# A change to a kernel

A Trainium2 kernel in Tile for eight cores. Each change is traced through the code before it is run; then its result is given, and at the end why.

## The inputs

From the reference program:

~~~python
D_MODEL = 1024
BATCH = 1
SEQ = 2048
DEPTH = 1
HEAD_DIM = 64
ATT_GROUPS = ((128, 1), (512, 4), (2048, 16))
HEADS_PER_GROUP = 4
N_ATT_HEADS = HEADS_PER_GROUP * len(ATT_GROUPS)
ATT_WIDTH = N_ATT_HEADS * HEAD_DIM
ATT_MERGED = HEADS_PER_GROUP * HEAD_DIM
BLK = 128
POOL_WINDOWS = (2, 4, 8, 16)
POOL_GROUP_WIDTH = 3 * D_MODEL // 16
POOL_WIDTH = POOL_GROUP_WIDTH * len(POOL_WINDOWS)
D_FF = 4 * D_MODEL
N_IN = 3 * ATT_WIDTH + POOL_WIDTH + 2 * D_MODEL
NORM_EPS = 1e-6
ALIBI_MAX_BIAS = 8.0
kernel_name = "hybrid_dilated_attn_pool_gated_block"
_drawn_inputs = setup_float32
def setup_float32(seed: int = 0) -> dict:
    key = jax.random.key(0)
    ks = jax.random.split(key, 12)
    f32 = jnp.float32
    def nrm(k, shape, fan_in):
        return jax.random.normal(k, shape, f32) * (fan_in ** -0.5)
    def gain(k, shape):
        return 1.0 + 0.02 * jax.random.normal(k, shape, f32)
    return {
        "x": jax.random.normal(ks[0], (BATCH, SEQ, D_MODEL), f32),
        "norm_mix_g": gain(ks[1], (DEPTH, D_MODEL)),
        "w_in": nrm(ks[2], (DEPTH, D_MODEL, N_IN), D_MODEL),
        "w_att_out": nrm(ks[3], (DEPTH, ATT_MERGED, D_MODEL), ATT_MERGED),
        "w_pool_grp": nrm(ks[4], (DEPTH, len(POOL_WINDOWS), POOL_GROUP_WIDTH, POOL_GROUP_WIDTH),
                          POOL_GROUP_WIDTH),
        "pool_scale": 1.0 + 0.1 * jax.random.normal(ks[5], (DEPTH, POOL_WIDTH), f32),
        "w_pool_out": nrm(ks[6], (DEPTH, POOL_WIDTH, D_MODEL), POOL_WIDTH),
        "w_out": nrm(ks[7], (DEPTH, D_MODEL, D_MODEL), D_MODEL),
        "norm_mlp_g": gain(ks[8], (DEPTH, D_MODEL)),
        "w_mlp_in": nrm(ks[9], (DEPTH, D_MODEL, D_FF), D_MODEL),
        "w_mlp_out": nrm(ks[10], (DEPTH, D_FF, D_MODEL), D_FF),
        "norm_final_g": gain(ks[11], (D_MODEL,)),
    }
def setup_float32(seed=0):
    import zlib
    import numpy as np
    out = dict(_drawn_inputs(seed))
    spreads = {}
    factors = {'norm_mix_g': 4.755, 'norm_mlp_g': 9.392, 'norm_final_g': 8.002}
    for name, (base, spread) in spreads.items():
        noise = np.random.default_rng([zlib.crc32(name.encode()), seed]).standard_normal(out[name].shape)
        drawn = base * np.exp(spread * noise) if base else spread * noise
        out[name] = __import__('jax').numpy.asarray(drawn.astype(out[name].dtype))
    for name, factor in factors.items():
        out[name] = (out[name] * factor).astype(out[name].dtype)
    return out
def setup_inputs():
    return {k: jnp.asarray(v).astype(jnp.bfloat16) for k, v in setup_float32(0).items()}
~~~

## The kernel

This version passes the check below. Lines that stand in the diff are not repeated here, as marked.

~~~python
from contextlib import ExitStack
import numpy as np
import concourse.bass as bass
import concourse.tile as tile
from concourse import mybir
from concourse.kernels.custom_comms.operand import get_peer_info
from concourse.libnrt import ArmIdentity
BF = mybir.dt.bfloat16
F16 = mybir.dt.float16
F32 = mybir.dt.float32
AF = mybir.ActivationFunctionType
ALU = mybir.AluOpType
ET = mybir.EngineType
GROUPS = [list(range(8))]
NEG = -1.0e30
EPS = 1e-6
NODE = 128
ARMS = [ArmIdentity(k, n=NODE) for k in range(NODE)]
ADDR = {a.logical: a.pa for a in ARMS}
def _rank(arm):
    return arm.logical % 8
def _peer(arm, r):
    return get_peer_info(arm.pa, ADDR[arm.logical - _rank(arm) + r])
def _inc_from(arm, r):
    return bin(get_peer_info(ADDR[arm.logical - _rank(arm) + r], arm.pa).peer_dma_mask).count("1")
def input_shard_spec():
    return {}
def _slope(h):
    return 2.0 ** (-8.0 * (h + 1.0) / 12.0)
def _base_table():
    out = np.full((8, 2, 128, 832), NEG, np.float32)
    p = np.arange(128)
    l, a, rh = p % 16, (p // 16) % 4, p // 64
    for c in range(8):
        for t in range(2):
            rho = 2 * t + rh
            iq = 16 * l + 4 * a + rho
            k = np.arange(384)
            st = 128 + iq[:, None] - k[None]
            ok = (st >= 0) & (st <= 128) & (256 * c - 128 + k[None] >= 0)
            out[c, t, :, :384] = np.where(ok, -st, NEG)
            for a2 in range(2):
                lk = np.arange(128)
                st = 16 * c + l[:, None] - lk[None]
                ok = (st >= 0) & ((a % 2) == a2)[:, None]
                out[c, t, :, 384 + 128 * a2 : 512 + 128 * a2] = np.where(ok, -st, NEG)
            lk = 64 * c - 128 + np.arange(192)
            st = (64 * c + 4 * l + a)[:, None] - lk[None]
            ok = (st >= 0) & (st <= 128) & (lk[None] >= 0)
            out[c, t, :, 640:832] = np.where(ok, -st, NEG)
    return out
def _pool_table():
    rc = np.zeros((8, 128, 6, 16), np.float32)
    for mt in range(6):
        for p in range(128):
            w = (2, 4, 8, 16)[(mt * 128 + p) // 192]
            for c in range(8):
                tt = 256 * c + np.arange(16)
                rc[c, p, mt] = 1.0 / np.minimum(tt + 1, w)
    return rc
def _np_bf(x):
    import ml_dtypes
    return x.astype(ml_dtypes.bfloat16)
def kernel(tc, ins, outs):
    with ExitStack() as ctx:
        _body(ctx, tc, ins, outs)
def _body(ctx, tc, ins, outs):
    nc = tc.nc
    x = ins["x"]
    w_in = ins["w_in"]
    out = outs[0]
    PSUM = bass.MemoryType.PSUM
    base_d = nc.inline_tensor(_np_bf(_base_table()), name="base_tab")
    rc_d = nc.inline_tensor(_pool_table(), name="rc_tab")
    hm = np.ones((8, 16, 1), np.float32)
    hm[0] = 0.0
# ... lines 77 to 86 stand in the diff
    act = ctx.enter_context(tc.tile_pool(name="act", bufs=1))
    small = ctx.enter_context(tc.tile_pool(name="small", bufs=4))
    rot = ctx.enter_context(tc.tile_pool(name="rot", bufs=2))
    biasp = ctx.enter_context(tc.tile_pool(name="biasp", bufs=4))
    ov = ctx.enter_context(tc.tile_pool(name="ov", bufs=1))
    ps_mm = ctx.enter_context(tc.tile_pool(name="ps_mm", bufs=2, space=PSUM))
    ps_s = ctx.enter_context(tc.tile_pool(name="ps_s", bufs=2, space=PSUM))
    ps_t = ctx.enter_context(tc.tile_pool(name="ps_t", bufs=1, space=PSUM))
    ps_o = ctx.enter_context(tc.tile_pool(name="ps_o", bufs=1, space=PSUM))
    KB = 1024
    _o = [0]
    def ovt(name, shape, dt, size, at=None):
        off = _o[0] if at is None else at
        tl = ov.tile(shape, dt, name=name, offset=off)
        if at is None:
            _o[0] += size
        return tl
    pooled = ovt("pooled", [128, 6, 256], BF, 3 * KB)
    mixT = ovt("mixT", [128, 6, 256], BF, 3 * KB)
    thp = ovt("thp", [128, 8, 256], F16, 4 * KB)
    pzr = [ovt(f"pz{i}", [128, 272], F32, 1088) for i in range(3)]
    psr = [ovt(f"ps{i}", [128, 272], F32, 1088) for i in range(2)]
    assert _o[0] <= 16 * KB
# ... lines 110 to 123 stand in the diff
    xh = const.tile([16, 1024], BF, name="xh")
    ident = const.tile([128, 128], BF, name="ident")
    grow = const.tile([22, 128], BF, name="grow")
    hmask = const.tile([16, 1], F32, name="hmask")
    nc.scalar.dma_start(out=ident[:], in_=id_d[:])
    nc.scalar.dma_start(out=grow[0:8, :], in_=ins["norm_mix_g"][0].rearrange("(k p) -> k p", p=128))
    nc.scalar.dma_start(out=grow[8:16, :], in_=ins["norm_mlp_g"][0].rearrange("(k p) -> k p", p=128))
    nc.scalar.dma_start(out=grow[16:22, :], in_=ins["pool_scale"][0].rearrange("(k p) -> k p", p=128))
    nc.scalar.dma_start(out=hmask[:], in_=hm_d[pid])
    QC, KC, VC, PC, GA, GP = 0, 768, 1536, 2304, 3072, 4096
    win_v = w_in[0].rearrange("(k p) n -> p k n", p=128)
# ... lines 135 to 224 stand in the diff
    junk = act.tile([128, 1024], BF, name="junk")
    uT = act.tile([128, 8, 272], BF, name="uT")
    pg = ps_o.tile([128, 512], F32, tag="o")
    pgv = pg[:].bitcast(BF)
    nc.tensor.transpose(pgv[:, 0:22], grow[:], ident[:22, :22])
    gT = const.tile([128, 22], F32, name="gT")
    nc.vector.tensor_copy(out=gT[:], in_=pgv[:, 0:22])
    scl = const.tile([128, 6], F32, name="scl")
    nc.vector.tensor_scalar_mul(scl[:], gT[:, 16:22], 0.5)
    xT = []
    for k0 in range(0, 8, 3):
        if k0 < 6:
            pt = ps_mm.tile([128, 512], F32, tag="mm")
        else:
            pt = ps_t.tile([128, 512], F32, tag="pT")
        xT.append(pt[:].bitcast(BF)[:, 0:816].rearrange("p (k n) -> p k n", k=3))
    for t in range(2):
        for kt in range(8):
            nc.tensor.transpose(
                xT[kt // 3][:, kt % 3, 16 + 128 * t : 144 + 128 * t], xt[t][:, kt * 128 : kt * 128 + 128], ident[:]
            )
    for kt in range(8):
        nc.tensor.transpose(xT[kt // 3][:, kt % 3, 0:16], xh[:, kt * 128 : kt * 128 + 128], ident[:16, :16])
    rb = ps_o.tile([128, 512], F32, tag="o")
    for i, (src, n, c0) in enumerate([(xt[0], 128, 16), (xt[1], 128, 144), (xh, 16, 0)]):
        ss = small.tile([n, 1], F32, tag="ss")
        nc.scalar.activation(out=junk[:n, :], in_=src[:], func=AF.Square, accum_out=ss[:])
        r = rstd_of(ss[:], n)
        if n == 16:
            nc.vector.tensor_mul(r[:], r[:], hmask[:])
        dg = rot.tile([128, 128], F32, tag="dg")
        nc.vector.tensor_scalar_mul(dg[:n, :n], identf[:n, :n], r[:])
        nc.tensor.matmul(rb[:, c0 : c0 + n], lhsT=ones[:n, :], rhs=dg[:n, :n], start=True, stop=True, skip_group_check=True)
    rbc = act.tile([128, 272], F32, name="rbc")
    nc.vector.tensor_copy(out=rbc[:], in_=rb[:, 0:272])
    for kt in range(8):
        nc.vector.scalar_tensor_tensor(
            uT[:, kt, :], xT[kt // 3][:, kt % 3, :], gT[:, kt : kt + 1], rbc[:], op0=ALU.mult, op1=ALU.mult
        )
    def mmT(ps, w, c0, n0, nn):
        for kt in range(8):
# ... lines 266 to 275 stand in the diff
        for g, d, c0, c1 in ((0, 1, 0, 384), (2, 16, 384, 640), (1, 4, 640, 832)):
            nc.gpsimd.tensor_scalar(
                b[:, c0:c1], baset[:, t, c0:c1], _slope(4 * g + h) * d, 1.0, op0=ALU.mult, op1=ALU.mult
            )
        bias[(t, h)] = b
    sk = ps_s.tile([128, 1024], F32, tag="S")
    sv = ps_s.tile([128, 1024], F32, tag="S")
    psk = [sk[:, 0:256], sk[:, 512:768]]
    psv = [sv[:, 0:256], sv[:, 512:768]]
    for kt in range(8):
        for pr in range(2):
            nc.tensor.matmul(psk[pr], lhsT=wA[:, kt, pr * 128 : pr * 128 + 128], rhs=uT[:, kt, 16:272], start=kt == 0, stop=kt == 7)
# ... lines 288 to 301 stand in the diff
                    lhsT=uT[:, kt, 16 + tt * 128 : 144 + tt * 128],
                    rhs=w[:, kt, 256:512],
# ... lines 304 to 364 stand in the diff
            mmT(ps[:, pr * 256 : pr * 256 + 256], w, c0 + pr * 128, 16, 256)
        for pr in range(2):
            nc.scalar.mul(
                out=qT[g][:, pr, :].rearrange("p (r a l) -> p r a l", r=4, a=4),
                in_=ps[:, pr * 256 : pr * 256 + 256].rearrange("p (l a r) -> p r a l", a=4, r=4),
                mul=0.125,
            )
    WS = (2, 4, 8, 16)
    def pz(mt):
        w, c0 = (wE, 256 + mt * 128) if mt < 2 else (wF, (mt - 2) * 128)
        ps = ps_mm.tile([128, 512], F32, tag="mm")
        mmT(ps[:, 0:272], w, c0, 0, 272)
        zt = pzr[mt % 3]
        nc.scalar.copy(out=zt[:], in_=ps[:, 0:272])
        wlo, whi = WS[(mt * 128) // 192], WS[(mt * 128 + 64) // 192]
        a, b = psr
        nc.vector.tensor_add(a[:, 1:272], zt[:, 1:272], zt[:, 0:271])
        hold = {2: a}
        cur, oth, sh, lo = a, b, 2, 1
        while sh < whi:
            p0 = 64 if sh >= wlo else 0
            lo += sh
            nc.vector.tensor_add(oth[p0:128, lo:272], cur[p0:128, lo:272], cur[p0:128, lo - sh : 272 - sh])
            cur, oth = oth, cur
            sh *= 2
            hold[sh] = cur
        parts = ((0, 64, wlo), (64, 128, whi)) if wlo != whi else ((0, 128, wlo),)
        for p0, p1, wd in parts:
            c = hold[wd]
            nc.vector.scalar_tensor_tensor(
                pooled[p0:p1, mt, 16:256], c[p0:p1, 32:272], 1.0 / wd, zt[p0:p1, 32:272], op0=ALU.mult, op1=ALU.subtract
            )
            hd = small.tile([128, 16], F32, tag="hd")
            nc.vector.tensor_mul(hd[p0:p1, :], c[p0:p1, 16:32], rct[p0:p1, mt, :])
            nc.vector.tensor_sub(pooled[p0:p1, mt, 0:16], hd[p0:p1, :], zt[p0:p1, 16:32])
    tha = act.tile([128, 8, 256], F16, name="tha")
    mP = act.tile([128, 8, 256], F32, name="mP")
    def gate(ws, dst, m2):
        ps = ps_mm.tile([128, 512], F32, tag="mm")
        for mm in range(2):
            mt = m2 * 2 + mm
            mmT(ps[:, mm * 256 : mm * 256 + 256], ws[mt // 4], (mt % 4) * 128, 16, 256)
        nc.scalar.activation(
            out=dst[:, m2 * 2 : m2 * 2 + 2, :].rearrange("p a b -> p (a b)"), in_=ps[:], func=AF.Tanh, scale=0.5
        )
    blocks = []
    for mt in range(6):
        for j in range(3):
            kt = mt - 1 + j
            if kt < 0 or kt > 5 or kt // 3 != mt // 3:
                continue
            used = False
            for ko in (0, 64):
                for mo in (0, 64):
                    kc, mc = kt * 128 + ko, mt * 128 + mo
                    if kc // 192 == mc // 192:
                        used = True
                        nc.gpsimd.tensor_copy(
                            out=grp[ko : ko + 64, mt, j, mo : mo + 64],
                            in_=grpc[ko : ko + 64, kt, mc % 192 : mc % 192 + 64],
                        )
            if used:
                blocks.append((mt, j, kt))
    def grpmix():
        for mt in range(6):
            bl = [(j, kt) for (m, j, kt) in blocks if m == mt]
            ps = ps_mm.tile([128, 512], F32, tag="mm")
            for n, (j, kt) in enumerate(bl):
                nc.tensor.matmul(
                    ps[:, 0:256], lhsT=grp[:, mt, j, :], rhs=pooled[:, kt, :], start=n == 0, stop=n == len(bl) - 1
                )
            nc.vector.tensor_scalar_mul(mixT[:, mt, :], ps[:, 0:256], scl[:, mt : mt + 1])
    def poolout(m2):
        ps = ps_mm.tile([128, 512], F32, tag="mm")
        for mm in range(2):
            mt = m2 * 2 + mm
            for kt in range(6):
                nc.tensor.matmul(
                    ps[:, mm * 256 : mm * 256 + 256],
                    lhsT=wPO[mt // 4][:, kt, (mt % 4) * 128 : (mt % 4) * 128 + 128],
                    rhs=mixT[:, kt, :],
                    start=kt == 0,
                    stop=kt == 5,
                )
        sl = slice(m2 * 2, m2 * 2 + 2)
        nc.vector.scalar_tensor_tensor(
            mP[:, sl, :].rearrange("p a b -> p (a b)"),
            thp[:, sl, :].rearrange("p a b -> p (a b)"),
            1.0,
            ps[:],
            op0=ALU.add,
            op1=ALU.mult,
        )
    aT = act.tile([128, 2, 256], BF, name="aT")
    s2t, PTt, otile = {}, {}, {}
    def att_S(i):
        t, pr, hh = i // 4, (i // 2) % 2, i % 2
        b = 64 * hh
# ... lines 463 to 469 stand in the diff
                nc.tensor.matmul(
                    S[32 * j : 32 * j + 32, 512 + 128 * a2 : 640 + 128 * a2],
                    lhsT=qT[2][hs, pr, 128 * t + 32 * j : 128 * t + 32 * j + 32],
                    rhs=K2[hs, :, pr, :].rearrange("p r (l a q) -> p q a r l", a=4, q=4)[:, rho, a_],
                    tile_position=(b, 32 * j), **kw,
                )
# ... lines 476 to 484 stand in the diff
        s2 = rot.tile([128, 832], F32, tag="s2")
        mx = small.tile([128, 1], F32, tag="mx")
        nc.vector.tensor_tensor_reduce(
            out=s2[:], in0=S[:, 128:960], in1=bias[(t, h)][:], scale=1.0, scalar=-3.0e38,
            op0=ALU.add, op1=ALU.max, accum_out=mx[:],
        )
        nmx = small.tile([128, 1], F32, tag="nmx")
        nc.vector.tensor_scalar_mul(nmx[:], mx[:], -1.0)
        P = Pt[i % 2]
        sm = small.tile([128, 1], F32, tag="sm")
        nc.scalar.activation(out=P[:, 0:832], in_=s2[:], func=AF.Exp, bias=nmx[:], accum_out=sm[:])
        rs = small.tile([128, 1], F32, tag="rs")
        nc.vector.reciprocal(out=rs[:], in_=sm[:])
        nc.vector.tensor_scalar(P[:, 0:832], P[:, 0:832], rs[:], 0.5, op0=ALU.mult, op1=ALU.mult)
# ... lines 499 to 509 stand in the diff
        b = 64 * hh
        h = pr * 2 + hh
        hs = slice(b, b + 64)
        ch = slice(64 * h, 64 * h + 64)
        PT = PTt[i]
        if hh == 0:
            otile[0] = ps_o.tile([128, 512], F32, tag="o", name="o")
# ... lines 517 to 537 stand in the diff
                in_=o[:, 0:128].rearrange("p (r a l) -> p r a l", r=2, a=4),
            )
    mT = act.tile([128, 8, 256], BF, name="mergedT")
    h = [act.tile([128, 1024], F32, name=f"h{t}") for t in range(2)]
    mlT = act.tile([128, 8, 256], BF, name="mlT")
    hid = ov.tile([128, 32, 256], BF, name="hid", offset=0)
    def attout(m4, t):
        ts_ = slice(128 * t, 128 * t + 128)
        ps = ps_mm.tile([128, 512], F32, tag="mm")
        for mm in range(4):
            mt = m4 * 4 + mm
            for kt in range(2):
                nc.tensor.matmul(
                    ps[:, mm * 128 : mm * 128 + 128],
                    lhsT=wAO[:, kt, mt * 128 : mt * 128 + 128],
                    rhs=aT[:, kt, ts_],
                    start=kt == 0,
                    stop=kt == 1,
                )
        sl = slice(m4 * 4, m4 * 4 + 4)
        tmp = rot.tile([128, 4, 128], F32, tag="mtmp")
        nc.vector.scalar_tensor_tensor(
            tmp[:], tha[:, sl, ts_], 1.0, ps[:].rearrange("p (a b) -> p a b", a=4), op0=ALU.add, op1=ALU.mult
        )
        nc.vector.tensor_add(mT[:, sl, ts_], tmp[:], mP[:, sl, ts_])
    ssh = {}
    def wout(t, nh):
        ps = ps_mm.tile([128, 512], F32, tag="mm")
        for kt in range(8):
            nc.tensor.matmul(
                ps[:], lhsT=mT[:, kt, 128 * t : 128 * t + 128], rhs=wOUT[nh][:, kt, :], start=kt == 0, stop=kt == 7
            )
        sl = slice(512 * nh, 512 * nh + 512)
        nc.vector.tensor_add(h[t][:, sl], ps[:], xt[t][:, sl])
# ... lines 572 to 583 stand in the diff
            nc.vector.scalar_tensor_tensor(m[:, sl], h[t][:, sl], r[:], gmlp[:, sl], op0=ALU.mult, op1=ALU.mult)
            ptt = (ps_t if nh == 0 else ps_o).tile([128, 512], F32, tag="pT" if nh == 0 else "o", name="ptm")
            pt = ptt[:].bitcast(BF)[:, 0:512].rearrange("p (k n) -> p k n", k=4)
            for kk in range(4):
                nc.tensor.transpose(pt[:, kk, :], m[:, nh * 512 + kk * 128 : nh * 512 + kk * 128 + 128], ident[:])
            eng = nc.scalar.copy if nh == 0 else nc.vector.tensor_copy
            eng(out=mlT[:, nh * 4 : nh * 4 + 4, 128 * t : 128 * t + 128], in_=pt)
    def relu2(dst, ps, i, shape):
        rl = rot.tile([128, 512], BF, tag="rl")
        nc.scalar.activation(out=rl[:], in_=ps[:], func=AF.Relu)
        v = rl[:].rearrange("p (a b) -> p a b", a=shape)
        nc.vector.tensor_mul(dst, v, v)
    def mlp_in_t(i, t):
        ts_ = slice(128 * t, 128 * t + 128)
        ps = ps_mm.tile([128, 512], F32, tag="mm")
        for ff in range(4):
            for kt in range(8):
                nc.tensor.matmul(
                    ps[:, ff * 128 : ff * 128 + 128], lhsT=w1[i][:, kt, ff * 128 : ff * 128 + 128], rhs=mlT[:, kt, ts_],
                    start=kt == 0, stop=kt == 7,
                )
        relu2(hid[:, i * 4 : i * 4 + 4, ts_], ps, i, 4)
    def mlp_in(i):
        for f2 in range(2):
            ps = ps_mm.tile([128, 512], F32, tag="mm")
            for ff in range(2):
                fc = (f2 * 2 + ff) * 128
                for kt in range(8):
                    nc.tensor.matmul(
                        ps[:, ff * 256 : ff * 256 + 256], lhsT=w1[i][:, kt, fc : fc + 128], rhs=mlT[:, kt, :],
                        start=kt == 0, stop=kt == 7,
                    )
            f0 = i * 4 + f2 * 2
            relu2(hid[:, f0 : f0 + 2, :], ps, f2, 2)
    qproj(0, wD, 0)
    qproj(1, wD, 256)
# ... lines 620 to 636 stand in the diff
        if i + 1 < 8:
            if i + 1 >= 4:
                make_bias(1, i + 1 - 4)
            att_S(i + 1)
        for f in fills[i]:
            f()
        att_T(i)
        if i > 0:
            att_PV(i - 1)
    att_PV(7)
    attout(0, 0)
    attout(1, 0)
    attout(0, 1)
    attout(1, 1)
    wout(0, 0)
    wout(0, 1)
    wout(1, 0)
    mlnorm(0)
    wout(1, 1)
    mlp_in_t(0, 0)
    mlp_in_t(1, 0)
    mlnorm(1)
    mlp_in_t(0, 1)
    mlp_in_t(1, 1)
    for i in range(2, 8):
        mlp_in(i)
    every = [ov.tile([128, 8, 1024], BF, name=f"every{t}", offset=(16 + 16 * t) * KB) for t in range(2)]
    accs, ssfs = {}, {}
    def mlp_out(t, nh):
        if nh == 0:
            accs[t] = ps_s.tile([128, 1024], F32, tag="S", name="acc")
            ssfs[t] = small.tile([128, 2], F32, tag=f"ssf{t}", name="ssf")
        acc, ss = accs[t], ssfs[t]
        sl = slice(512 * nh, 512 * nh + 512)
        for kt in range(32):
            nc.tensor.matmul(
                acc[:, sl], lhsT=hid[:, kt, 128 * t : 128 * t + 128], rhs=w2[4 * nh + kt // 8][:, kt % 8, :],
                start=kt == 0, stop=kt == 31,
            )
# ... lines 676 to 682 stand in the diff
        recv = cc.sems[t]
        for arm in tc.SwitchCoreId([ET.Pool], n=NODE):
            rank = _rank(arm)
            to = _peer(arm, 0)
            if rank:
                cc.remote_dma(
                    every[t][:, rank, :], y[:], remote_sem=recv, pid=to.peer_pid, routing_id=to.peer_routing_id,
                    dma_engine_mask=to.peer_dma_mask,
                )
            else:
                cc.wait_entry_barrier(synchronizes=[every[t][:]])
                nc.gpsimd.dma_start(out=ov_[:, 0, :], in_=y[:])
                cc.wait_inc(recv, sum(_inc_from(arm, r) for r in range(1, 8)), acquire=[every[t][:]])
                nc.gpsimd.dma_start(out=ov_[:, 1:8, :], in_=every[t][:, 1:8, :])
    with tc.collective(
        replica_groups=GROUPS, shared_outs=[e[:] for e in every], sems=2, alternate_barrier_sems=True
    ) as cc:
        mlp_out(0, 0)
        mlp_out(1, 0)
        mlp_out(0, 1)
        finish(0, cc)
        mlp_out(1, 1)
        finish(1, cc)
~~~

## The check

Each version is built for the chip and then run in the instruction-level simulator with its race detector on. The run must end, and the outputs must be finite and agree with the reference within bounds. A version can fail by a data race, a semaphore race, a deadlock, NaN or inf, wrong values, a read of memory that it has not written, or a refusal by the build. The simulator fills memory that was never written with NaN and refuses most reads of bytes that still belong to an earlier tile. Tile gives a tile its slot at its first write; tiles of one tag take their slots in the order in which the code first writes them, while other ready work may be reordered; a deadlock over slots is found when the kernel is built.

## Change 1, to the kernel above

~~~diff
--- before.py
+++ after.py
@@ -77,10 +77,6 @@
     hm_d = nc.inline_tensor(hm, name="halo_mask")
     id_d = nc.inline_tensor(_np_bf(np.eye(128, dtype=np.float32)), name="ident_tab")
     pid = nc.partition_id()
-    k1_all = nc.dram_tensor("k1_all", [8, 128, 512], BF)
-    k0_all = nc.dram_tensor("k0_all", [8, 128, 512], BF)
-    v0_all = nc.dram_tensor("v0_all", [8, 2, 128, 256], BF)
-    v1_all = nc.dram_tensor("v1_all", [8, 2, 128, 256], BF)
     v2_all = nc.dram_tensor("v2_all", [8, 2, 128, 256], BF)
     const = ctx.enter_context(tc.tile_pool(name="const", bufs=1))
     wpool = ctx.enter_context(tc.tile_pool(name="wpool", bufs=6))
@@ -110,14 +106,22 @@
     _o[0] = 16 * KB
     K2 = ovt("K2", [128, 8, 2, 256], BF, 8 * KB)
     V2 = ovt("V2", [128, 16, 256], BF, 8 * KB)
-    V1a = ovt("V1a", [128, 4, 256], BF, 2 * KB)
-    V1b = ovt("V1b", [128, 4, 256], BF, 2 * KB)
-    K1 = ovt("K1", [128, 2, 3, 256], BF, 3 * KB)
-    K0 = ovt("K0", [128, 2, 384], BF, 1536)
-    V0h = ovt("V0h", [128, 256], BF, 512)
-    kown = [ovt(f"kown{g}", [128, 2, 256], BF, KB) for g in range(3)]
-    vown = [ovt(f"vown{g}", [128, 2, 256], BF, KB) for g in range(3)]
+    KV1 = ovt("KV1", [128, 3, 1024], BF, 6 * KB)
+    KV0h = ovt("KV0h", [128, 512], BF, KB)
+    kv0s = ovt("kv0s", [128, 512], BF, KB)
+    K0 = ovt("K0", [128, 2, 256], BF, KB)
+    V0 = ovt("V0", [128, 256], BF, 512)
+    kown2 = ovt("kown2", [128, 2, 256], BF, KB)
+    vown2 = ovt("vown2", [128, 2, 256], BF, KB)
     qT = [ovt(f"qT{g}", [128, 2, 256], BF, KB) for g in range(3)]
+    assert _o[0] <= 48 * KB
+    def hold(dma, ready):
+        tc.add_manual_dep(
+            dma.ins,
+            ready.ins.name,
+            mybir.DependencyInfo(mybir.DependencyClass.Sync, mybir.DependencyReason.DATA),
+            reason="exchange first",
+        )
     order = tc.manual_schedule(engines={ET.PE, ET.SP, ET.Pool})
     ctx.enter_context(order)
     xt = [const.tile([128, 1024], BF, name=f"xt{t}") for t in range(2)]
@@ -135,90 +139,35 @@
     def wtile():
         return wpool.tile([128, 8, 512], BF, tag="w", name="wt")
     def ld(wt, o, c0, n):
-        nc.sync.dma_start(out=wt[:, :, o : o + n], in_=win_v[:, :, c0 : c0 + n])
-    wA, wB, wC = wtile(), wtile(), wtile()
-    ld(wA, 0, KC + 512, 256)
+        return nc.sync.dma_start(out=wt[:, :, o : o + n], in_=win_v[:, :, c0 : c0 + n])
+    wA, wB, wC, wD = wtile(), wtile(), wtile(), wtile()
     for t in range(2):
         nc.sync.dma_start(out=xt[t][:], in_=x[0, bass.ds(pid * 256 + t * 128, 128), :])
     nc.sync.dma_start(out=xh[:], in_=x[0, bass.ds(((pid + 7) % 8) * 256 + 240, 16), :])
+    ld(wA, 0, KC + 512, 256)
     ld(wA, 256, VC + 512, 256)
     ld(wB, 0, KC + 256, 256)
     ld(wB, 256, VC + 256, 256)
     ld(wC, 0, KC, 256)
     ld(wC, 256, VC, 256)
-    wD, wE, wF = wtile(), wtile(), wtile()
     ld(wD, 0, QC, 512)
-    ld(wE, 0, QC + 512, 256)
-    ld(wE, 256, PC, 256)
-    ld(wF, 0, PC + 256, 512)
-    grpc = const.tile([128, 6, 192], BF, name="grpc")
-    wg = ins["w_pool_grp"][0]
-    for p0, p1, kt, g, r0 in ((0, 128, 0, 0, 0), (0, 64, 1, 0, 128), (64, 128, 1, 1, 0), (0, 128, 2, 1, 64)):
-        nc.sync.dma_start(
-            out=grpc[p0:p1, kt : kt + 4 : 3, :],
-            in_=wg[g : g + 3 : 2, r0 : r0 + p1 - p0, :].rearrange("g r c -> r g c"),
-        )
-    wG = [wtile() for _ in range(2)]
-    for i in range(2):
-        ld(wG[i], 0, GP + 512 * i, 512)
-    wH = [wtile() for _ in range(2)]
-    for i in range(2):
-        ld(wH[i], 0, GA + 512 * i, 512)
-    wPO = [wtile() for _ in range(2)]
-    for i in range(2):
-        nc.sync.dma_start(
-            out=wPO[i][:, 0:6, :],
-            in_=ins["w_pool_out"][0].rearrange("(k p) n -> p k n", p=128)[:, :, 512 * i : 512 * i + 512],
-        )
-    wAO = const.tile([128, 2, 1024], BF, name="wAO")
-    nc.sync.dma_start(out=wAO[:], in_=ins["w_att_out"][0].rearrange("(k p) n -> p k n", p=128))
-    gmlp = const.tile([128, 1024], BF, name="gmlp")
-    nc.sync.dma_start(out=gmlp[:], in_=ins["norm_mlp_g"][:].to_broadcast([128, 1024]))
-    wOUT = [wtile() for _ in range(2)]
-    for i in range(2):
-        nc.sync.dma_start(
-            out=wOUT[i][:],
-            in_=ins["w_out"][0].rearrange("(k p) n -> p k n", p=128)[:, :, 512 * i : 512 * i + 512],
-        )
-    w1 = []
-    for i in range(8):
-        wt = wtile()
-        nc.sync.dma_start(
-            out=wt[:],
-            in_=ins["w_mlp_in"][0].rearrange("(k p) n -> p k n", p=128)[:, :, 512 * i : 512 * i + 512],
-        )
-        w1.append(wt)
-    w2 = []
-    for i in range(8):
-        wt = wtile()
-        nc.sync.dma_start(
-            out=wt[:],
-            in_=ins["w_mlp_out"][0].rearrange("(k p) n -> p k n", p=128)[
-                :, 8 * (i % 4) : 8 * (i % 4) + 8, 512 * (i // 4) : 512 * (i // 4) + 512
-            ],
-        )
-        w2.append(wt)
-    gfin = const.tile([128, 1024], BF, name="gfin")
-    nc.sync.dma_start(out=gfin[:], in_=ins["norm_final_g"][:].unsqueeze(0).to_broadcast([128, 1024]))
+    baset = const.tile([128, 2, 832], BF, name="baset")
+    nc.sync.dma_start(out=baset[:], in_=base_d[pid].rearrange("t p c -> p t c"))
     rct = const.tile([128, 6, 16], F32, name="rct")
-    baset = const.tile([128, 2, 832], BF, name="baset")
-    nc.gpsimd.dma_start(out=baset[:], in_=base_d[pid].rearrange("t p c -> p t c"))
-    nc.gpsimd.dma_start(out=rct[:], in_=rc_d[pid])
     epst = const.tile([128, 1], F32, name="epst")
     nc.vector.memset(epst[:], EPS)
     ones = const.tile([128, 128], F32, name="ones")
     nc.vector.memset(ones[:], 1.0)
     grp = const.tile([128, 6, 3, 128], BF, name="grp")
     nc.vector.memset(grp[:], 0.0)
-    nc.vector.memset(V1b[64:128], 0.0)
-    Pt = [act.tile([128, 896], BF, name=f"P{i}") for i in range(2)]
-    for i in range(2):
-        nc.vector.memset(Pt[i][:, 832:896], 0.0)
+    Pt = [act.tile([128, 832], BF, name=f"P{i}") for i in range(2)]
     identf = const.tile([128, 128], F32, name="identf")
     nc.vector.tensor_copy(out=identf[:], in_=ident[:])
-    def rstd_of(ss, n):
+    def rstd_of(ss, n, more=None):
         r = small.tile([n, 1], F32, tag="rstd")
-        nc.scalar.activation(out=r[:], in_=ss, func=AF.Sqrt, bias=epst[:n, :], scale=1.0 / 1024)
+        nc.scalar.activation(
+            out=r[:], in_=ss, func=AF.Sqrt, bias=epst[:n, :] if more is None else more, scale=1.0 / 1024
+        )
         r2 = small.tile([n, 1], F32, tag="rstd2")
         nc.vector.reciprocal(out=r2[:], in_=r[:])
         return r2
@@ -266,10 +215,6 @@
             nc.tensor.matmul(
                 ps, lhsT=w[:, kt, c0 : c0 + 128], rhs=uT[:, kt, n0 : n0 + nn], start=kt == 0, stop=kt == 7
             )
-    def kv_evac(g, psk, psv):
-        for pr in range(2):
-            nc.vector.tensor_copy(out=kown[g][:, pr, :], in_=psk[pr])
-            nc.scalar.copy(out=vown[g][:, pr, :], in_=psv[pr])
     bias = {}
     def make_bias(t, h):
         b = biasp.tile([128, 832], F32, tag="bias", name="bias")
@@ -288,14 +233,40 @@
     for kt in range(8):
         for tt in range(2):
             nc.tensor.matmul(psv[tt], lhsT=uT[:, kt, 16 + tt * 128 : 144 + tt * 128], rhs=wA[:, kt, 256:512], start=kt == 0, stop=kt == 7)
-    kv_evac(2, psk, psv)
-    def kv(w, g):
+    for pr in range(2):
+        nc.vector.tensor_copy(out=kown2[:, pr, :], in_=psk[pr])
+        ready2 = nc.scalar.copy(out=vown2[:, pr, :], in_=psv[pr])
+    def kmm(w):
         ps = ps_mm.tile([128, 512], F32, tag="mm")
         for pr in range(2):
             mmT(ps[:, pr * 256 : pr * 256 + 256], w, pr * 128, 16, 256)
-        nc.vector.tensor_copy(out=kown[g][:].rearrange("p a b -> p (a b)"), in_=ps[:])
-        ps = ps_mm.tile([128, 512], F32, tag="mm")
-        for tt in range(2):
+        return ps
+    def kv1(w):
+        ps = kmm(w)
+        nc.vector.tensor_copy(out=KV1[:, 2, 0:512], in_=ps[:])
+        ps = ps_mm.tile([128, 512], F32, tag="mm")
+        for rr in range(2):
+            for kt in range(8):
+                for hv in range(2):
+                    rho = 2 * rr + hv
+                    nc.tensor.matmul(
+                        ps[64 * hv : 64 * hv + 64, rr * 256 : rr * 256 + 256],
+                        lhsT=uT[:, kt, 16 + rho : 272 : 4],
+                        rhs=w[:, kt, 256:512],
+                        start=kt == 0,
+                        stop=kt == 7,
+                        skip_group_check=True,
+                        tile_position=(0, 64 * hv),
+                    )
+        nc.scalar.copy(out=KV1[:, 2, 512:1024], in_=ps[:])
+    def kv0(w):
+        ps = kmm(w)
+        nc.vector.tensor_copy(
+            out=kv0s[:, 0:256].rearrange("p (a b) -> p a b", a=2), in_=ps[:].rearrange("p (a b) -> p a b", a=2)[:, :, 128:256]
+        )
+        nc.vector.tensor_copy(out=K0[:].rearrange("p a b -> p (a b)"), in_=ps[:])
+        ps = ps_mm.tile([128, 512], F32, tag="mm")
+        for tt in (1, 0):
             for kt in range(8):
                 nc.tensor.matmul(
                     ps[:, tt * 256 : tt * 256 + 256],
@@ -304,61 +275,96 @@
                     start=kt == 0,
                     stop=kt == 7,
                 )
-        nc.scalar.copy(out=vown[g][:].rearrange("p a b -> p (a b)"), in_=ps[:])
+        ready = nc.scalar.copy(out=kv0s[:, 256:512], in_=ps[:, 256:512])
+        nc.scalar.copy(out=V0[:], in_=ps[:, 0:256])
+        return ready
     def reload2():
         nc.gpsimd.dma_start(
             out=V2[:].rearrange("p r c -> p (r c)"),
             in_=v2_all[:].rearrange("r t p c -> (r t p c)").rearrange("(l n) -> l n", l=128),
         )
-    def reload1():
-        v1f = v1_all[:].rearrange("r t p c -> r (t p c)").rearrange("r (l n) -> r l n", l=64)
-        for d in range(2):
-            src = (pid + 6 + d) % 8
-            nc.gpsimd.dma_start(
-                out=K1[:, :, d, :], in_=k1_all[bass.ds(src, 1)].rearrange("r p (a b) -> p (r a) b", a=2)
-            )
-            nc.gpsimd.dma_start(
-                out=V1a[64 * d : 64 * d + 64].rearrange("p r c -> p (r c)"),
-                in_=v1f[bass.ds(src, 1)].rearrange("r l n -> (r l) n"),
-            )
-        nc.gpsimd.dma_start(
-            out=V1b[0:64].rearrange("p r c -> p (r c)"),
-            in_=v1f[bass.ds(pid, 1)].rearrange("r l n -> (r l) n"),
-        )
-        nc.vector.tensor_copy(out=K1[:, :, 2, :], in_=kown[1][:])
-    def reload0():
-        src = (pid + 7) % 8
-        nc.gpsimd.dma_start(
-            out=K0[:, :, 0:128],
-            in_=k0_all[bass.ds(src, 1)].rearrange("r p (a b) -> p (r a) b", a=2)[:, :, 128:256],
-        )
-        nc.gpsimd.dma_start(out=V0h[:], in_=v0_all[bass.ds(src, 1)].rearrange("r t p c -> p (r t) c")[:, 1, :])
-        nc.vector.tensor_copy(out=K0[:, :, 128:384], in_=kown[0][:])
-    kv(wB, 1)
-    kv(wC, 0)
-    for h in range(2):
+    kv1(wB)
+    ready0 = kv0(wC)
+    for h in range(4):
         make_bias(0, h)
     K2f = K2[:].rearrange("p r a b -> p r (a b)")
-    kinf = [kown[g][:].rearrange("p a b -> p (a b)") for g in range(3)]
-    moves = [
-        (K2f, kinf[2], "R p f -> S p R f"),
-        (v2_all[:], vown[2][:], "R p t c -> S R t p c"),
-        (k1_all[:], kinf[1], "R p f -> S R p f"),
-        (v1_all[:], vown[1][:], "R p t c -> S R t p c"),
-        (k0_all[:], kinf[0], "R p f -> S R p f"),
-        (v0_all[:], vown[0][:], "R p t c -> S R t p c"),
-    ]
-    with tc.collective(replica_groups=GROUPS, shared_outs=[m[0] for m in moves], sems=6) as cc:
-        incs = [
-            cc.remote_dma_broadcast_einops(o, i, remote_sem=sem, repeat=p) for (o, i, p), sem in zip(moves, cc.sems)
-        ]
-        for (o, _, _), sem, n in zip(moves, cc.sems, incs):
-            cc.wait_inc(sem, n, acquire=[o])
-    for h in range(2, 4):
-        make_bias(0, h)
+    with tc.collective(replica_groups=GROUPS, shared_outs=[K2f, v2_all[:], KV1[:], KV0h[:]], sems=5) as cc:
+        sK2, sV2, s1a, s1b, s0 = cc.sems
+        nK2 = cc.remote_dma_broadcast_einops(
+            K2f, kown2[:].rearrange("p a b -> p (a b)"), remote_sem=sK2, repeat="R p f -> S p R f"
+        )
+        nV2 = cc.remote_dma_broadcast_einops(v2_all[:], vown2[:], remote_sem=sV2, repeat="R p t c -> S R t p c")
+        for arm in tc.SwitchCoreId([ET.Pool], n=NODE):
+            rank = _rank(arm)
+            for dst, src, sem, step in (
+                (KV1[:, 1, :], KV1[:, 2, :], s1a, 1),
+                (KV1[:, 0, :], KV1[:, 2, :], s1b, 2),
+                (KV0h[:], kv0s[:], s0, 1),
+            ):
+                to = _peer(arm, (rank + step) % 8)
+                cc.remote_dma(
+                    dst, src, remote_sem=sem, pid=to.peer_pid, routing_id=to.peer_routing_id,
+                    dma_engine_mask=to.peer_dma_mask,
+                )
+            for dst, sem, step in ((KV1[:, 1, :], s1a, 1), (KV1[:, 0, :], s1b, 2), (KV0h[:], s0, 1)):
+                cc.wait_inc(sem, _inc_from(arm, (rank - step) % 8), acquire=[dst])
+        cc.wait_inc(sV2, nV2, acquire=[v2_all[:]])
+        cc.wait_inc(sK2, nK2, acquire=[K2f])
     reload2()
-    reload1()
-    reload0()
+    wE, wF = wtile(), wtile()
+    hold(ld(wE, 0, QC + 512, 256), ready2)
+    ld(wE, 256, PC, 256)
+    ld(wF, 0, PC + 256, 512)
+    nc.sync.dma_start(out=rct[:], in_=rc_d[pid])
+    grpc = const.tile([128, 6, 192], BF, name="grpc")
+    wg = ins["w_pool_grp"][0]
+    for p0, p1, kt, g, r0 in ((0, 128, 0, 0, 0), (0, 64, 1, 0, 128), (64, 128, 1, 1, 0), (0, 128, 2, 1, 64)):
+        nc.sync.dma_start(
+            out=grpc[p0:p1, kt : kt + 4 : 3, :],
+            in_=wg[g : g + 3 : 2, r0 : r0 + p1 - p0, :].rearrange("g r c -> r g c"),
+        )
+    wG = [wtile() for _ in range(2)]
+    hold(ld(wG[0], 0, GP, 512), ready0)
+    ld(wG[1], 0, GP + 512, 512)
+    wH = [wtile() for _ in range(2)]
+    for i in range(2):
+        ld(wH[i], 0, GA + 512 * i, 512)
+    wPO = [wtile() for _ in range(2)]
+    for i in range(2):
+        nc.sync.dma_start(
+            out=wPO[i][:, 0:6, :],
+            in_=ins["w_pool_out"][0].rearrange("(k p) n -> p k n", p=128)[:, :, 512 * i : 512 * i + 512],
+        )
+    wAO = const.tile([128, 2, 1024], BF, name="wAO")
+    nc.sync.dma_start(out=wAO[:], in_=ins["w_att_out"][0].rearrange("(k p) n -> p k n", p=128))
+    gmlp = const.tile([128, 1024], BF, name="gmlp")
+    gfin = const.tile([128, 1024], BF, name="gfin")
+    nc.sync.dma_start(out=gmlp[:], in_=ins["norm_mlp_g"][:].to_broadcast([128, 1024]))
+    nc.sync.dma_start(out=gfin[:], in_=ins["norm_final_g"][:].unsqueeze(0).to_broadcast([128, 1024]))
+    wOUT = [wtile() for _ in range(2)]
+    for i in range(2):
+        nc.sync.dma_start(
+            out=wOUT[i][:],
+            in_=ins["w_out"][0].rearrange("(k p) n -> p k n", p=128)[:, :, 512 * i : 512 * i + 512],
+        )
+    w1 = []
+    for i in range(8):
+        wt = wtile()
+        nc.sync.dma_start(
+            out=wt[:],
+            in_=ins["w_mlp_in"][0].rearrange("(k p) n -> p k n", p=128)[:, :, 512 * i : 512 * i + 512],
+        )
+        w1.append(wt)
+    w2 = []
+    for i in range(8):
+        wt = wtile()
+        nc.sync.dma_start(
+            out=wt[:],
+            in_=ins["w_mlp_out"][0].rearrange("(k p) n -> p k n", p=128)[
+                :, 8 * (i % 4) : 8 * (i % 4) + 8, 512 * (i // 4) : 512 * (i // 4) + 512
+            ],
+        )
+        w2.append(wt)
     def qproj(g, w, c0):
         ps = ps_mm.tile([128, 512], F32, tag="mm")
         for pr in range(2):
@@ -463,7 +469,9 @@
         hs = slice(b, b + 64)
         S = ps_s.tile([128, 1024], F32, tag="S")
         kw = dict(start=True, stop=True, skip_group_check=True)
-        nc.tensor.matmul(S[:, 128:512], lhsT=qT[0][hs, pr, 128 * t : 128 * t + 128], rhs=K0[hs, pr, :], **kw)
+        q0 = qT[0][hs, pr, 128 * t : 128 * t + 128]
+        nc.tensor.matmul(S[:, 128:256], lhsT=q0, rhs=KV0h[hs, 128 * pr : 128 * pr + 128], **kw)
+        nc.tensor.matmul(S[:, 256:512], lhsT=q0, rhs=K0[hs, pr, :], **kw)
         for a2 in range(2):
             for j in range(4):
                 rho, a_ = 2 * t + j // 2, 2 * (j % 2) + a2
@@ -476,9 +484,9 @@
         for j in range(2):
             rho = 2 * t + j
             nc.tensor.matmul(
-                S[64 * j : 64 * j + 64, 768:960],
+                S[64 * j : 64 * j + 64, 768:960].rearrange("p (d l) -> p d l", d=3),
                 lhsT=qT[1][hs, pr, 128 * t + 64 * j : 128 * t + 64 * j + 64],
-                rhs=K1[hs, pr, :, :].rearrange("p d (l r) -> p r (d l)", r=4)[:, rho, :],
+                rhs=KV1[hs, :, 256 * pr : 256 * pr + 256].rearrange("p d (l r) -> p r d l", r=4)[:, rho],
                 tile_position=(b, 64 * j), **kw,
             )
         h = pr * 2 + hh
@@ -499,11 +507,17 @@
     def att_T(i):
         P = Pt[i % 2]
         pTt = ps_t.tile([128, 512], F32, tag="pT")
-        pT = pTt[:].bitcast(BF)[:, 0:896]
-        for kb in range(7):
+        pT = pTt[:].bitcast(BF)[:, 0:832]
+        for kb in range(5):
             nc.tensor.transpose(pT[:, kb * 128 : kb * 128 + 128], P[:, kb * 128 : kb * 128 + 128], ident[:])
-        PT = rot.tile([128, 7, 128], BF, tag="PT")
-        nc.vector.tensor_copy(out=PT[:].rearrange("p a b -> p (a b)"), in_=pT)
+        for c0 in range(640, 832, 64):
+            for b in (0, 64):
+                nc.tensor.transpose(
+                    pT[b : b + 64, c0 : c0 + 64], P[b : b + 64, c0 : c0 + 64], ident[b : b + 64, b : b + 64],
+                    tile_position=(b, b),
+                )
+        PT = rot.tile([128, 832], BF, tag="PT")
+        nc.vector.tensor_copy(out=PT[:], in_=pT)
         PTt[i] = PT
     def att_PV(i):
         t, pr, hh = i // 4, (i // 2) % 2, i % 2
@@ -517,21 +531,22 @@
         o = otile[0]
         oo = o[hs, 0:128]
         kw = dict(skip_group_check=True, tile_position=(0, b))
-        v0s = [V0h[:, ch], vown[0][:, 0, ch], vown[0][:, 1, ch]]
+        v0s = [KV0h[:, 256 + 64 * h : 320 + 64 * h], V0[:, ch], kv0s[:, 256 + 64 * h : 320 + 64 * h]]
         for kb in range(3):
-            nc.tensor.matmul(oo, lhsT=v0s[kb], rhs=PT[:, kb, :], start=kb == 0, stop=False, **kw)
+            nc.tensor.matmul(oo, lhsT=v0s[kb], rhs=PT[:, 128 * kb : 128 * kb + 128], start=kb == 0, stop=False, **kw)
         for j in range(4):
             rho = 2 * t + j // 2
             for a2 in range(2):
                 a_ = 2 * (j % 2) + a2
                 q0 = 32 * j + 16 * a2
-                nc.tensor.matmul(oo[:, q0 : q0 + 16], lhsT=V2[:, 4 * a_ + rho, ch], rhs=PT[:, 3 + a2, q0 : q0 + 16],
-                                 start=False, stop=False, **kw)
-        for j in range(2):
-            rho = 2 * t + j
-            for kb, V1 in ((5, V1a), (6, V1b)):
-                nc.tensor.matmul(oo[:, 64 * j : 64 * j + 64], lhsT=V1[:, rho, ch], rhs=PT[:, kb, 64 * j : 64 * j + 64],
-                                 start=False, stop=kb == 6, **kw)
+                nc.tensor.matmul(oo[:, q0 : q0 + 16], lhsT=V2[:, 4 * a_ + rho, ch],
+                                 rhs=PT[:, 384 + 128 * a2 + q0 : 400 + 128 * a2 + q0], start=False, stop=False, **kw)
+        v0 = 512 + 256 * t + 64 * h
+        for d in range(3):
+            for j in range(2):
+                js = slice(64 * j, 64 * j + 64)
+                nc.tensor.matmul(oo[:, js], lhsT=KV1[js, d, v0 : v0 + 64], rhs=PT[js, 640 + 64 * d : 704 + 64 * d],
+                                 start=False, stop=d == 2, skip_group_check=True, tile_position=(64 * j, b))
         if hh == 1:
             nc.vector.tensor_copy(
                 out=aT[:, pr, :].rearrange("p (l a r) -> p r a l", a=4, r=4)[:, 2 * t : 2 * t + 2],
@@ -572,12 +587,12 @@
         ss = small.tile([128, 2], F32, tag=f"ssa{t}", name="ssa") if nh == 0 else ssh[t]
         ssh[t] = ss
         nc.scalar.activation(out=junk[:, sl], in_=h[t][:, sl], func=AF.Square, accum_out=ss[:, nh : nh + 1])
-    def sumss(ss):
-        s1 = small.tile([128, 1], F32, tag="ss")
-        nc.vector.tensor_add(s1[:], ss[:, 0:1], ss[:, 1:2])
-        return s1
+    def rstd2(ss):
+        e0 = small.tile([128, 1], F32, tag="ss")
+        nc.vector.tensor_scalar(e0[:], ss[:, 0:1], 1.0 / 1024, EPS, op0=ALU.mult, op1=ALU.add)
+        return rstd_of(ss[:, 1:2], 128, e0[:])
     def mlnorm(t):
-        r = rstd_of(sumss(ssh[t])[:], 128)
+        r = rstd2(ssh[t])
         m = rot.tile([128, 1024], BF, tag="m")
         for nh in range(2):
             sl = slice(512 * nh, 512 * nh + 512)
@@ -620,17 +635,15 @@
     qproj(2, wE, 0)
     for mt in range(6):
         pz(mt)
-    gate(wG, thp, 0)
-    gate(wG, thp, 1)
     fills = {
-        0: [lambda: gate(wG, thp, 2)],
-        1: [lambda: gate(wG, thp, 3)],
-        2: [lambda: gate(wH, tha, 0)],
-        3: [lambda: gate(wH, tha, 1)],
-        4: [grpmix, lambda: poolout(0)],
-        5: [lambda: poolout(1), lambda: poolout(2)],
-        6: [lambda: gate(wH, tha, 2), lambda: poolout(3)],
-        7: [lambda: gate(wH, tha, 3)],
+        0: [lambda: gate(wG, thp, 0)],
+        1: [lambda: gate(wG, thp, 1)],
+        2: [lambda: gate(wG, thp, 2)],
+        3: [grpmix, lambda: gate(wG, thp, 3)],
+        4: [lambda: gate(wH, tha, 0), lambda: poolout(0)],
+        5: [lambda: gate(wH, tha, 1), lambda: poolout(1)],
+        6: [lambda: gate(wH, tha, 2), lambda: poolout(2)],
+        7: [lambda: gate(wH, tha, 3), lambda: poolout(3)],
     }
     att_S(0)
     for i in range(8):
@@ -676,7 +689,7 @@
         nc.vector.tensor_add(h[t][:, sl], acc[:, sl], h[t][:, sl])
         nc.scalar.activation(out=junk[:, sl], in_=h[t][:, sl], func=AF.Square, accum_out=ss[:, nh : nh + 1])
     def finish(t, cc):
-        r = rstd_of(sumss(ssfs[t])[:], 128)
+        r = rstd2(ssfs[t])
         y = rot.tile([128, 1024], BF, tag="m")
         nc.vector.scalar_tensor_tensor(y[:], h[t][:], r[:], gfin[:], op0=ALU.mult, op1=ALU.mult)
         ov_ = out[0].rearrange("(r t p) d -> t p r d", t=2, p=128)[t]
~~~

### Trace

1. Hunks in order.
- The DRAM tensors k1_all, k0_all, v0_all and v1_all go; v2_all stays.
- The `ov` layout changes: KV1, KV0h, kv0s, K0, V0, kown2 and vown2 replace the old tiles, and `hold` is added.
- SP loads are reordered: xt and xh come first, later weights move behind the exchange, and baset and rct move to SP. Pt shrinks to 832 columns, and `rstd_of` gains `more`.
- kv_evac and kv become kmm, kv1 and kv0. kv1 has a strided lhsT and column tiles.
- The exchange has five semaphores, point-to-point sends in `SwitchCoreId` arms, and two broadcasts.
- att_S reads KV0h, K0 and KV1. att_T uses five full transposes and six 64x64 ones in bank "pT". att_PV uses KV0h, V0, kv0s, and KV1 with tile_position `(64 * j, b)` in bank "o".
- rstd2 replaces sumss, and the fills are shuffled.

2. Space in `ov`, in KB from 16: K2 8, V2 8, KV1 6, KV0h 1, kv0s 1, K0 1, V0 0.5, kown2 1, vown2 1, qT 3. That is 16 + 30.5 = 46.5, so `assert _o[0] <= 48 * KB` holds. KV1 is 3*1024*2 = 6144 bytes, which matches its 6 KB.

3. Removed and shadowed names. `hold` in `_body` meets `hold = {2: a}` inside pz; that one is local to the nested function, and the outer calls are unaffected. V1b's memset leaves with V1b. The Pt memset of 832:896 leaves with those columns: exp writes `P[:, 0:832]`, and the transposes read five blocks to 640 and then 640..832. Every byte read is written.

4. Weight slots, six of tag "w". First writes run wA, wB, wC, wD, wE, wF, then wG[0] in wA's slot, wG[1] in wB's, wH in wC's and wD's, wPO in wE's and wF's, and wOUT in wG's. Can SP block what it feeds? wH[1] needs qproj(1) done, which reads only wD and uT. wPO needs pz done, whose rct load precedes it on SP. wOUT needs `gate(wG, thp, 3)` in fill 3, where grpmix needs grpc, loaded earlier. w1[0..3] need wH and wPO finished in fill 7. The two `hold` edges point at ACT copies that come from wA and wC, loaded before. No cycle appears.

5. Bias slots. Four tiles are made before the collective with bufs=4. make_bias(1, 0) comes at i=3, after att_S(0) has read the first. baset is loaded on SP before any slot wait or `hold` wait there. This closes.

6. kv1. `uT[:, kt, 16 + rho : 272 : 4]` for rho=0 gives 16..268, 64 entries; for rho=3 it gives 19..271, also 64. Output for hv=1 lies on partitions 64..127. Do interleaved start flags clear the other group? The Trainium skill's PSUM page gives a first matmul's clearing region as the bank on the quadrants written: hv=0 owns quadrants 0-1, hv=1 owns 2-3. rr=1 starts only after rr=0 has ended, and clearing affects bits, not data. Different column tiles on the same rows may share a bank in disjoint partitions. Sound.

7. kv0. kv0s[:, 0:256] takes columns 128:256 of each pr, 2*128 = 256. The V half for tt=1 lands in kv0s[:, 256:512] and tt=0 in V0. att_PV's list is halo V, V0, kv0s, in key order 0..383. att_S puts the halo in S[:,128:256] and own keys in S[:,256:512]. The order agrees with the table.

8. Exchange. Rank 0 sends KV1 slot 2 to rank 1's slot 1 and rank 2's slot 0, and kv0s to rank 1's KV0h. It waits on s1a from rank 7, s1b from rank 6 and s0 from rank 7; the middle rank 3 waits on 2, 1 and 2. Each semaphore has one sender per receiver, and the count comes from that sender's mask by `_inc_from`. All sends precede the waits in the arm, so no ring deadlock follows. Acquires name slots 0, 1 and KV0h; slot 2 is written locally by kv1 before. How the builder treats slot 2 inside `shared_outs` is not printed.

9. Group 1 indices. att_S writes (d l) into S[64j.., 768:960], with keys d=0 two cores back, 1 one back, 2 own; the table's `64 * c - 128 + np.arange(192)` has that order. Wrapped cores are masked by `lk >= 0`. In att_T, P[b:b+64, c0:c0+64] goes to pT[b:b+64, c0:c0+64], so PT[64j+key, 640+64d+query]. att_PV reads KV1[js, d, 512+256t+64h], where partition 64j+l holds rho=2t+j. Values agree.

10. The small transposes use tile positions (0,0) and (64,64) in one bank. The outputs are partitions 0..63 and 64..127, hence different quadrants. The measured error on the skill's PSUM page is for row tiles meeting in one bank and quadrant, so this pair does not match that case, though the guide quoted there forbids different row tiles in one bank at all. It stays a lesser doubt.

11. att_PV, new tail: `oo[:, js], lhsT=KV1[js, d, v0 : v0 + 64]`, `tile_position=(64 * j, b)`. For i=0, b=0:
- d=0, j=0: rows 0..63, row tile 0, output partitions 0..63, columns 0..63 of bank "o".
- d=0, j=1: rows 64..127, row tile 64, output partitions 0..63, columns 64..127 of the same bank.
- d=1 repeats, and the last trip, d=2, ends with j=1.

Are these two kept apart? They sit next to each other on PE, in the order of the manual schedule, on distinct row groups, and write distinct columns, so neither depends on the other's data. The Trainium skill's TensorE page says that matmuls on distinct row groups run concurrently, starting about 4 ns apart; queue order keeps start and end order but does not prevent overlap. Its PSUM page says that two TensorE writes from different row tiles of one tiling mode into one bank and quadrant raise the collision error at 4 or more fp32 columns. Here there are 64. Nothing printed puts a semaphore or a separate PSUM tile between them, and Tile gives two TensorE instructions queue order only.

12. Does the removed code have this pattern? V1a and V1b were read with all 128 rows at tile_position (0, b), so each matmul held every row group. The V2 matmuls still do. In att_S, b is fixed for one S tile. The pairing of row tiles in one bank and quadrant is new.

13. rstd2: e0 = ss0/1024 + EPS is the bias, and scale 1/1024 applies to ss1; the sum equals the former expression. Each fill's poolout(m2) follows gate(wG, thp, m2), and grpmix comes in fill 3 before poolout(0).

14. Weighing. Shapes, slots, counts and values close. The remaining fault is step 11: overlapping writes of two row tiles to bank "o", same quadrants, in every att_PV. The forecast is a PSUM bank conflict; the uncertainty is whether the detector follows two writes of one engine.

Verdict before the run: it fails with a data race (chance of passing: 42 in 100).

### Result

The version failed with a data race.

~~~text
concourse.bass_interp.WorkerRaceCondition: Worker process crashed during simulation: 2 (exit code 1), 3 (exit code 1), 4 (exit code 1), 5 (exit code 1), 6 (exit code 1), 7 (exit code 1), 8 (exit code 1)
Worker 2 raised bass_rust.PsumBankConflict: PSUM bank conflict (core 1): PE WRITE(o_1596) and the earlier PE WRITE(o_1596) both use PSUM bank 7, partitions 0-31, and nothing orders them: the earlier instruction is PE instruction #673 and engine PE is only synchronized with PE instructions through #571. PSUM collision: two Tensor Engine matmuls from different row tiles (stationary operands at SBUF partitions 0 and 64, tiling mode 64x64) write the same PSUM bank quadrant (partitions 0-63 and 0-63) without ordering. The PE array runs different row tiles of one tiling mode concurrently; on trn2 th [cut]
Prior Instruction I-1608 :  PE Matmult out=[dt.float32@o_1596_set:[[512, 64], [1, 64]]] in=[dt.bfloat16@PT_1539_set+640:[[832, 64], [1, 64]], dt.bfloat16@KV1_144_set+512:[[3072, 64], [1, 64]]] start_tensor_calc=False stop_tensor_calc=False tile_size=(64, 64) tile_position=(0, 0) ldweights=False  layer=timed_kernel
Current Instruction I-1609 :  PE Matmult out=[dt.float32@o_1596_set+64:[[512, 64], [1, 64]]] in=[dt.bfloat16@PT_1539_set+53888:[[832, 64], [1, 64]], dt.bfloat16@KV1_144_set+197120:[[3072, 64], [1, 64]]] start_tensor_calc=False stop_tensor_calc=False tile_size=(64, 64) tile_position=(64, 0) ldweights=False  layer=timed_kernel
Prior Instruction Traceback:
File "kernel.py", line 66, in kernel
_body(ctx, tc, ins, outs)
File "kernel.py", line 658, in _body
att_PV(i - 1)
File "kernel.py", line 548, in att_PV
nc.tensor.matmul(oo[:, js], lhsT=KV1[js, d, v0 : v0 + 64], rhs=PT[js, 640 + 64 * d : 704 + 64 * d],
~~~

## Trying a fix

Step 11 found it: I-1608 at `tile_position=(0, 0)` and I-1609 at `(64, 0)` both write bank 7, partitions 0-63, unordered. All eight banks are taken, so the repair must contract all 128 rows at once, over a right-hand operand holding zeros outside its two diagonal blocks.

~~~diff
--- before.py
+++ after.py
@@ -162,4 +162,7 @@
     nc.vector.memset(grp[:], 0.0)
     Pt = [act.tile([128, 832], BF, name=f"P{i}") for i in range(2)]
+    diag = [act.tile([128, 3, 128], BF, name=f"diag{i}") for i in range(2)]
+    for i in range(2):
+        nc.vector.memset(diag[i][:], 0.0)
     identf = const.tile([128, 128], F32, name="identf")
     nc.vector.tensor_copy(out=identf[:], in_=ident[:])
@@ -517,6 +520,11 @@
                     tile_position=(b, b),
                 )
-        PT = rot.tile([128, 832], BF, tag="PT")
-        nc.vector.tensor_copy(out=PT[:], in_=pT)
+        PT = rot.tile([128, 640], BF, tag="PT")
+        nc.vector.tensor_copy(out=PT[:], in_=pT[:, 0:640])
+        for b in (0, 64):
+            nc.vector.tensor_copy(
+                out=diag[i % 2][b : b + 64, :, b : b + 64],
+                in_=pT[b : b + 64, 640:832].rearrange("p (d l) -> p d l", d=3),
+            )
         PTt[i] = PT
     def att_PV(i):
@@ -544,8 +552,6 @@
         v0 = 512 + 256 * t + 64 * h
         for d in range(3):
-            for j in range(2):
-                js = slice(64 * j, 64 * j + 64)
-                nc.tensor.matmul(oo[:, js], lhsT=KV1[js, d, v0 : v0 + 64], rhs=PT[js, 640 + 64 * d : 704 + 64 * d],
-                                 start=False, stop=d == 2, skip_group_check=True, tile_position=(64 * j, b))
+            nc.tensor.matmul(oo, lhsT=KV1[:, d, v0 : v0 + 64], rhs=diag[i % 2][:, d, :],
+                             start=False, stop=d == 2, **kw)
         if hh == 1:
             nc.vector.tensor_copy(
~~~

Every matmul into bank "o" now spans all 128 rows at `(0, b)`, so no two row tiles meet there. The zeros cancel the other half's values, and KV1 is finite on all partitions. Two `diag` tiles add 1536 bytes per partition and PT gives back 768. `diag[i % 2]` is rewritten only after att_PV(i - 2) in program order. The small transposes stay in separate quadrants. A later fault in the tail or the outputs may still appear. Chance of passing: 83 in 100.

The patched version passed the check.

The run confirms that the unordered pair is gone and the outputs agree; nothing was run on a chip. The patch cures the fault, giving up the two 64-row matmuls for each `d` and any overlap between them. "must contract all 128 rows" is too strong: a drain between the PE matmuls could serve. "Every matmul into bank "o"" holds in `att_PV` only: `rb` takes `ones[:n, :]` with n = 16.

## Why change 1 failed

The rule that decides is in the message and on the Trainium skill's PSUM page: different row tiles of one tiling mode may not write one bank and quadrant unordered, disjoint columns or not. On a chip that page measured error 1004 at 4 or more fp32 columns. Before the change V1b filled 64 rows only, and `nc.vector.memset(V1b[64:128], 0.0)` with the zeroed columns 832:896 of `Pt` let its matmul take all 128, so PE queue order was enough.

The trace in hindsight. The forecast was right. Step 11 decided it, and step 12 rightly found the pairing new. Step 8's reason for finding no ring deadlock is false: `cc.wait_inc`, as called here, only declares the count and does not itself hold an engine, so the order of sends and waits in these arms does not matter; later accesses of the acquired buffers wait. Step 8 left one point to unprinted builder code, slot 2 inside `shared_outs`; the patched version passes with it. The result settles the doubt in step 14: the detector does follow two PE writes. Step 10's doubt over the small transposes is settled for the checker, since the patched version keeps them: their outputs lie in different quadrants. No run shows that pair on a chip.

To carry over. When a change splits a matmul's contraction rows into tiles, check whether matmuls on different row tiles write the same PSUM bank and quadrant; disjoint columns and PE queue order do not keep them apart.
